# A change to a kernel

A Trainium2 kernel in raw Bass. Each change is traced through the code before it is run; then its result is given, and at the end why.

## The inputs

From the reference program:

~~~python
D_MODEL = 1024
BATCH = 1
SEQ = 512
DEPTH = 2
GRID_W = 64
CTX_LEN = 256
N_MIXERS = 2
RMS_EPS = 1e-6
RW_HEAD = 64
RW_WIDTH = D_MODEL
RW_HEADS = RW_WIDTH // RW_HEAD
W_LORA = 64
A_LORA = 64
RW_IN_COLS = 4 * RW_WIDTH + 2 * (W_LORA + A_LORA)
RW_MIX_COLS = 3 * RW_WIDTH + 2 * (W_LORA + A_LORA)
GN_EPS = 64e-5
DA_HEADS = 8
DA_HEAD = 64
DA_VHEAD = 2 * DA_HEAD
DA_QW = DA_HEADS * 2 * DA_HEAD
DA_VW = DA_HEADS * DA_VHEAD
DA_GW = DA_VW
DA_IN_COLS = 2 * DA_QW + DA_VW + DA_GW
SUBLN_EPS = 1e-5
ROPE_THETA = 10000.0
ROPE_FREQS = DA_HEAD // 4
Q_BLOCK = 128
N_A = (DEPTH + 1) // 2
N_B = DEPTH // 2
HEAD_DIM = 64
N_HEADS_MOBA = 6
N_HEADS_DIL = 6
N_HEADS_MEM = 4
D_MOBA = N_HEADS_MOBA * HEAD_DIM
D_DIL = N_HEADS_DIL * HEAD_DIM
D_MEM = N_HEADS_MEM * HEAD_DIM
D_MIX = D_MOBA + D_DIL + D_MEM
D_IN = 4 * D_MOBA + 4 * D_DIL + 2 * D_MEM
N_MEM = 256
MOBA_BLOCK = 256
MOBA_TOPK = 3
MOBA_Q_CHUNK = 32
DIL_PATTERNS = ((128, 1), (512, 4), (2048, 16))
EPS = 1e-6
def setup_inputs(seed=0):
    out = dict(first_inputs(seed))
    for name, value in second_inputs(seed + 1).items():
        if name != "x":
            out[name + "_2"] = value
    return out
def setup_inputs(seed=0):
    import zlib
    import numpy as np
    out = dict(_drawn_inputs(seed))
    spreads = {}
    factors = {'norm_g': 6.221,
     'rw_w2': 8.0,
     'rw_a0': 7.242,
     'rw_a2': 7.408,
     'rw_gn_g': 45.395,
     'rw_gn_b': 42.481,
     'da_qn': 8.0,
     'da_kn': 8.0,
     'da_lam': 8.0,
     'da_subln': 64.0,
     'mem_2': 2.775,
     'norm_g_2': 8.0,
     'mem_norm_g_2': 25.204,
     'qk_g_2': 8.0}
    for name, (base, spread) in spreads.items():
        noise = np.random.default_rng([zlib.crc32(name.encode()), seed]).standard_normal(out[name].shape)
        drawn = base * np.exp(spread * noise) if base else spread * noise
        out[name] = jnp.asarray(drawn.astype(out[name].dtype))
    for name, factor in factors.items():
        out[name] = (out[name] * factor).astype(out[name].dtype)
    return out
~~~

## The kernel

This version passes the check below. Parts that the changes do not touch are left out, as marked.

~~~python
from collections import Counter, namedtuple
from contextlib import ExitStack
import math
import numpy as np
import concourse.bass as bass
from concourse import mybir
ALU = mybir.AluOpType
ACT = mybir.ActivationFunctionType
F32 = mybir.dt.float32
F32R = mybir.dt.float32r
AX = mybir.AxisListType
NCTX, NLAT, NT = 256, 512, 768
SBUF_BASE, SBUF_BYTES = 16512, 212832
# ... lines 14 to 18 left out
for _name, _w in (("cs", 16), ("ada_b", 48), ("norm_g", 16), ("mu", 26), ("kk", 8), ("ka", 8), ("rk", 8),
                  ("gn_g", 8), ("gn_b", 8), ("a0", 16), ("w0", 16), ("qn", 1), ("kn", 1), ("subln", 1), ("ng2", 16),
# ... lines 21 to 57 left out
        before, upto = (s < q, s <= q) if d == 0 else (s > q, s >= q)
# ... lines 59 to 89 left out
NAMES = (
# ... lines 91 to 104 left out
    "nr_sq nr_mul nr_rq nr_rk nr_sin nr_cos nr_sum tok_t tok_c "
    "sc_mm sm_max sm_neg sm_exp sm_df tr_mm tr_a tr_v pv_mm pv_c pv_sq pv_n at_y yt_hi yt_lo x1_in mem_in out"
# ... lines 107 to 136 left out
        self.at = Counter()
        self.top = 0
        self.psum = ctx.enter_context(nc.psum_tensor("ps", [128, 8, 512], F32))
# ... lines 140 to 175 left out
class Weights:
    def __init__(self, K, c, name, plan):
        self.K, self.plan = K, plan
# ... lines 179 to 197 left out
    def split_hi(self, e, n):
        if n < len(self.plan):
# ... lines 200 to 202 left out
            e.activation(self.hi[:, n % 2], self.raw[:, n % 3], ACT.Copy).then_inc(self.K.s.w_hi, 1)
# ... lines 204 to 208 left out
def product_pe(K, e, W, n, x, cols, banks, free, ready=None):
# ... lines 210 to 234 left out
        for n, a, b, bank in parts:
# ... lines 236 to 247 left out
class Rstd:
    def __init__(self, K, name, times, sums=True):
        self.K = K
# ... lines 251 to 262 left out
    def act(self, e, i, m, r, eps, n):
# ... lines 264 to 268 left out
        e.activation(r, r, ACT.Exp, scale=-0.5).then_inc(self.exp, 1)
# ... lines 270 to 290 left out
class Norm:
    def __init__(self, K, c, name, tag, x, W, streams, A, B, hT, n, own, banks, like=None):
        s = K.s
        self.K, self.x, self.W, self.streams, self.A, self.B, self.hT, self.n, self.own = (
            K, x, W, streams, A, B, hT, n, own)
# ... lines 296 to 336 left out
    def act_root(self, e):
        e.wait_ge(self.ss, self.ss0 + 8)
        for j in range(len(self.cols)):
# ... lines 340 to 343 left out
            e.activation(r, r, ACT.Exp, scale=-0.5).then_inc(self.rs.exp, 1)
# ... lines 345 to 356 left out
    def act_modulate(self, e):
        for k in range(9):
# ... lines 359 to 364 left out
            if k != 1:
                z = max(k - 1, 0)
                e.wait_ge(self.K.s.nx_add, self.add0 + z + 1)
                e.activation(self.hT[0][:, z, 0:self.W], self.x[:, z, :], ACT.Copy).then_inc(self.hi, 1)
    def act_tail(self, e):
        e.wait_ge(self.ss, self.ss0 + 8)
        for j in range(len(self.cols)):
# ... lines 372 to 376 left out
            e.activation(r, r, ACT.Exp, scale=-0.5).then_inc(self.rs.exp, 1)
        for k in range(9):
            if k:
# ... lines 380 to 383 left out
                e.activation(self.hT[0][:, k - 1, 0:self.W], self.place(k - 1), ACT.Copy).then_inc(self.hi, 1)
# ... lines 385 to 390 left out
    def dve_tail(self, e, before=lambda: None):
# ... lines 392 to 416 left out
        self.K, self.layer, self.ring, self.mrow = K, layer, ring, mrow
# ... lines 418 to 439 left out
        K = self.K
# ... lines 441 to 444 left out
        K, AB = self.K, self.K.AB[:, self.layer]
# ... lines 446 to 452 left out
class Early(Modulation):
# ... lines 454 to 468 left out
    def act_row(self, e, c):
# ... lines 470 to 472 left out
        e.activation(self.mrow[:, c % 2, :], self.acc(c), ACT.Copy).then_inc(self.K.s.mod_row, 1)
    def pe_turn(self, e, c):
        K = self.K
# ... lines 476 to 484 left out
class Tiled(Modulation):
# ... lines 486 to 490 left out
    def act_row(self, e, c, src):
        e.wait_ge(self.K.s.mod_mm, self.mm0 + 4 * c + 4)
        e.activation(self.mrow[:, :], src, ACT.Copy).then_inc(self.K.s.mod_row, 1)
# ... lines 494 to 499 left out
class Mix:
    def __init__(self, K, c):
        self.K, T = K, K.T
# ... lines 503 to 534 left out
        K = self.K
# ... lines 536 to 544 left out
    def act_mix(self, e, n, m, mucol, dst, gp=None, bonus=0):
        K, s, i = self.K, self.K.s, m % 2
# ... lines 547 to 549 left out
        def sink(j, a, b):
# ... lines 551 to 553 left out
            elif j == 0:
                e.wait_ge(s.pad_zero, 6)
            o = 1 if a == 0 else 2
            e.activation(pad[:, a + o:b + o], K.psum[:, (2 * n + j) % 4, 0:b - a], ACT.Copy).then_inc(s.evac_a, 1)
# ... lines 558 to 565 left out
        for (a, b), o in zip(self.cols, (0, 1)):
            e.activation(dst[:, a:b], pad[:, a + o + 1:b + o + 1], ACT.Copy,
                         scale=self.omu[:, 0, mucol:mucol + 1]).then_inc(s.mix_own, 1)
    def dve_mix(self, e, n, m, mucol, dst):
        K, s, i = self.K, self.K.s, m % 2
# ... lines 571 to 594 left out
        K, s = self.K, self.K.s
# ... lines 596 to 621 left out
    @staticmethod
# ... lines 623 to 633 left out
        K, s = self.K, self.K.s
# ... lines 635 to 643 left out
        K, s = self.K, self.K.s
# ... lines 645 to 673 left out
        K, s = self.K, self.K.s
# ... lines 675 to 682 left out
    def act_post(self, e, gp):
        K, s, S9 = self.K, self.K.s, self.s9[gp % 2]
# ... lines 685 to 691 left out
        e.activation(S9[:, 7, :], k[:, :], ACT.Copy, scale=kk).then_inc(s.kk_raw, 1)
# ... lines 693 to 700 left out
        for d in range(2):
            e.wait_ge(s.cum_v, 3 * gp + 1 + 2 * d)
            K.exp_ln(e)
            e.activation(self.inverse(d), self.before(d)[0], ACT.Exp, scale=DECAY).then_inc(s.dec_a, 1)
            e.wait_ge(s.dec_a, 4 * gp + 2 * d + 1)
            e.activation(self.er[:, d], self.er[:, d], ACT.Exp, scale=-DECAY).then_inc(s.dec_a, 1)
        yield
        for x, (a, b) in enumerate(self.HALVES):
            for d in range(2):
                e.wait_ge(s.la_mm, 4 * gp + 2 * x + d + 1)
                K.table[0] = "sig"
                e.activation(S9[:, 3 * d, a:b], K.psum[:, 4 + d, 0:b - a], ACT.Sigmoid,
                             bias=K.Q("a0", 8 * d + gp, 1)).then_inc(s.a_sig, 1)
# ... lines 714 to 723 left out
    @staticmethod
# ... lines 725 to 727 left out
        K, s, u = self.K, self.K.s, gp % 2
# ... lines 729 to 734 left out
        K, s, u = self.K, self.K.s, gp % 2
# ... lines 736 to 797 left out
        K, s = self.K, self.K.s
# ... lines 799 to 822 left out
        K, s, u = self.K, self.K.s, gp % 2
# ... lines 824 to 827 left out
        K, s = self.K, self.K.s
# ... lines 829 to 853 left out
    def act_last(self, e):
        K, s, S9 = self.K, self.K.s, self.s9[1]
# ... lines 856 to 861 left out
        e.activation(S9[:, 7, :], k[:, :], ACT.Copy, scale=kk).then_inc(s.kk_raw, 1)
# ... lines 863 to 869 left out
        for d in range(2):
            e.wait_ge(s.cum_v, 22 + 2 * d)
            K.exp_ln(e)
            e.activation(self.inverse(d), self.before(d)[0], ACT.Exp, scale=DECAY).then_inc(s.dec_a, 1)
            e.wait_ge(s.dec_a, 29 + 2 * d)
            e.activation(self.er[:, d], self.er[:, d], ACT.Exp, scale=-DECAY).then_inc(s.dec_a, 1)
            yield
        for x, (a, b) in enumerate(self.HALVES):
            for d in range(2):
                e.wait_ge(s.la_mm, 28 + 2 * x + d + 1)
                K.table[0] = "sig"
                e.activation(S9[:, 3 * d, a:b], K.psum[:, 4 + d, 0:b - a], ACT.Sigmoid,
                             bias=K.Q("a0", 8 * d + 7, 1)).then_inc(s.a_sig, 1)
# ... lines 883 to 890 left out
        K, s, S9, k = self.K, self.K.s, self.s9[1], self.kb[1]
# ... lines 892 to 955 left out
        K, s = self.K, self.K.s
# ... lines 957 to 978 left out
        K = self.K
# ... lines 980 to 990 left out
        K, s = self.K, self.K.s
# ... lines 992 to 1006 left out
        K, s = self.K, self.K.s
# ... lines 1008 to 1033 left out
        K, s = self.K, self.K.s
# ... lines 1035 to 1053 left out
    def pool(self, e, fill):
# ... lines 1055 to 1060 left out
        for i in range(2):
            for cc in (0, 257, 770):
                e.memset(self.pads[i][:, cc:cc + 1], 0.0).then_inc(s.pad_zero, 1)
# ... lines 1064 to 1079 left out
class Scan:
    def __init__(self, K, c, mix):
        self.K = K
# ... lines 1083 to 1100 left out
        self.S = K.sb(c, "S", [2, 4, 64])
# ... lines 1102 to 1114 left out
        self.use, self.pp_use, self.ro_use, self.turn_use = [], {}, {}, {}
        n = Counter()
        for u in range(24):
            if self.turn(u) is not None:
                self.turn_use[u] = len(self.use)
                self.use.append((s.mod_out, self.mod.out0 + self.turn(u) + 1))
            self.pp_use[u] = len(self.use)
            for sem in (s.pp_a, s.pp_a, s.pp_v, s.pp_v):
                n[sem] += 1
                self.use.append((sem, n[sem]))
            for gp in self.read_with(u):
                self.ro_use[gp] = len(self.use)
                n[s.pp_v] += 1
                self.use.append((s.pp_v, n[s.pp_v]))
                self.use.append((s.ra_m, self.rs.done(2 * gp + 1)))
        self.iv = [(s.iv_mm0, s.iv_a0, s.iv_v0), (s.iv_mm1, s.iv_a1, s.iv_v1)]
    @staticmethod
    def turn(u):
        return u // 2 - 2 if u in range(4, 15, 2) else None
    @staticmethod
    def chunks(u):
        return range(2 * u - 4, 2 * u - 2) if 2 <= u < 14 else ()
    @staticmethod
# ... lines 1138 to 1140 left out
    @staticmethod
# ... lines 1142 to 1154 left out
        K, s, w, g, i = self.K, self.K.s, u % 2, u // 6, 6 - 2 * (u % 4)
# ... lines 1156 to 1175 left out
    def free(self, e, i):
        if i:
            e.wait_ge(*self.use[i - 1])
    def pe_prepare(self, e, u):
        K, s, ps, w = self.K, self.K.s, self.K.psum, u % 3
# ... lines 1181 to 1225 left out
    @staticmethod
    def both(d):
        return slice(d, d + 2)
    def act_prepare(self, e, u):
        s, ps, w, i = self.K.s, self.K.psum, u % 3, self.pp_use[u]
        both = ps[:, 0:2, :].rearrange("x k n -> x (k n)")
        if u >= 3:
            e.wait_ge(*self.iv_at(u - 3, mm=16))
        elif u == 2:
            e.wait_ge(s.st_sp, 96)
        e.wait_ge(s.pp_mm, i + 1)
        e.activation(self.BK[w][:, 2:4].rearrange("x n t -> x (n t)"), both, ACT.Copy).then_inc(s.pp_a, 1)
        yield
        e.wait_ge(s.pp_mm, i + 2)
        e.activation(self.vax[w][:].rearrange("x k q j t -> x (k q j t)"), both, ACT.Copy).then_inc(s.pp_a, 1)
# ... lines 1241 to 1250 left out
        s, ps, w, i = self.K.s, self.K.psum, u % 3, self.pp_use[u]
# ... lines 1252 to 1310 left out
    def pe_level(self, e, u, l, b):
        K, ps = self.K, self.K.psum
# ... lines 1313 to 1317 left out
        for d, q in QUADS:
            for c, h in TILES:
# ... lines 1320 to 1322 left out
                elif b == "p":
# ... lines 1324 to 1330 left out
        ps = self.K.psum
# ... lines 1332 to 1346 left out
    def pe_invert(self, e, u):
        K, s, ps, w = self.K, self.K.s, self.K.psum, u % 3
        x, mm = 2 + 2 * (u % 2), self.iv[u % 2][0]
        e.wait_ge(*self.use[self.pp_use[u] + 2])
# ... lines 1351 to 1379 left out
        e.wait_ge(*self.use[self.pp_use[u] + 1])
        e.wait_ge(*self.use[self.pp_use[u] + 3])
# ... lines 1382 to 1409 left out
        for d, c in QUADS:
            for p, j in TILES:
                e.matmul(ps[half(j), 6 + p, self.place(u, d, c)], self.vax[w][half(p), 0, 2 * d + c, j, :],
                         self.V[half(p), c, 0, blk64(2 * d + j)], start=(d, c) == (0, 0), stop=False,
                         skip_group_check=True)
            for p, j in TILES:
                m = e.matmul(ps[half(j), 6 + p, blk64(4 + 2 * d + c)], self.V[half(p), c, 1, blk64(2 * d + j)],
                             self.vax[w][half(p), 0, 2 * d + c, j, :], start=False, stop=False, skip_group_check=True)
        m.then_inc(mm, 1)
        yield
    def act_invert(self, e, u):
        s, ps = self.K.s, self.K.psum
# ... lines 1422 to 1427 left out
        e.activation(self.D1.rearrange("x q j t -> x (q j t)"), ps[:, x, :], ACT.Copy).then_inc(a, 1)
# ... lines 1429 to 1432 left out
        elif u == 1:
            e.wait_ge(s.st_sp, 96)
        for l in range(1, 5):
            e.wait_ge(*self.iv_at(u, mm=2 * l + 2))
            e.activation(self.DE[u % 2][:, 1 - l % 2, :, 0:256], banks[:, :, 0:256], ACT.Copy).then_inc(a, 1)
            yield
            e.wait_ge(*self.iv_at(u, mm=2 * l + 3))
            e.activation(self.DE[u % 2][:, 1 - l % 2, :, 256:512], banks[:, :, 256:512], ACT.Copy).then_inc(a, 1)
# ... lines 1441 to 1447 left out
        e.activation(self.E6[:, :, :], banks[:, :, 0:256], ACT.Copy).then_inc(a, 1)
# ... lines 1449 to 1452 left out
        e.activation(self.Z[:, :, :], banks, ACT.Copy).then_inc(a, 1)
# ... lines 1454 to 1457 left out
    def dve_invert(self, e, u):
        s, ps, w = self.K.s, self.K.psum, u % 3
# ... lines 1460 to 1471 left out
        for l in range(1, 6):
# ... lines 1473 to 1478 left out
            elif l == 1:
# ... lines 1480 to 1508 left out
    def pe_chain(self, e, u):
        s, ps = self.K.s, self.K.psum
        S = self.S
        e.wait_ge(*self.iv_at(u, mm=16))
        e.wait_ge(*self.iv_at(u, v=8))
        for h in range(2):
# ... lines 1515 to 1520 left out
            for d, p in QUADS:
                c = h if d == 0 else 1 - h
                for j in range(2):
                    e.matmul(ps[half(j), 6 + p, blk64(4 + 2 * d + c)], self.QG[half(j), u % 2, c, 1, 2 * p + d, :],
                             S[half(j), sc, 2 * p + d, :], start=False, stop=False, skip_group_check=True)
            for d, p in QUADS:
                c = h if d == 0 else 1 - h
                for j in range(2):
                    m = e.matmul(ps[half(j), 6 + p, self.place(u, d, c)], S[half(j), sc, 2 * p + d, :],
                                 self.QG[half(j), u % 2, c, 0, 2 * p + d, :], start=False, stop=h == 1,
                                 skip_group_check=True)
# ... lines 1532 to 1534 left out
        s, ps, S = self.K.s, self.K.psum, self.S
# ... lines 1536 to 1550 left out
    def dve_output(self, e, u):
# ... lines 1552 to 1555 left out
        if self.first(u, 0):
            if u == 0:
                e.wait_ge(self.mix.st_out[1], 384)
            if u >= 12 and u % 6 == 0:
                e.wait_ge(*self.use[self.ro_use[2 * (u // 6 - 2) + 1]])
# ... lines 1561 to 1570 left out
        K, s = self.K, self.K.s
# ... lines 1572 to 1588 left out
    def act_readout(self, e, gp):
        K, s = self.K, self.K.s
# ... lines 1591 to 1594 left out
        e.wait_ge(*self.use[i])
# ... lines 1596 to 1601 left out
        for j, (a, b) in enumerate(self.cols):
# ... lines 1603 to 1606 left out
            e.activation(rr[:, a:b], rr[:, a:b], ACT.Exp, scale=-0.5).then_inc(self.rs.exp, 1)
        yield
    def dve_readout(self, e, gp):
        K, s = self.K, self.K.s
# ... lines 1611 to 1627 left out
        K, s = self.K, self.K.s
# ... lines 1629 to 1689 left out
        K, s = self.K, self.K.s
# ... lines 1691 to 1721 left out
class Mid:
    def __init__(self, K, c, W, scan):
        self.K, self.W, self.scan, self.mod = K, W, scan, scan.mod
# ... lines 1725 to 1744 left out
        K, s, scan = self.K, self.K.s, self.scan
# ... lines 1746 to 1761 left out
    def pool(self, e):
        K, s = self.K, self.K.s
# ... lines 1764 to 1767 left out
        for k in range(6):
# ... lines 1769 to 1771 left out
            elif k == 3:
# ... lines 1773 to 1792 left out
    def act(self, e):
        K, s, rs = self.K, self.K.s, self.scan.rs
# ... lines 1795 to 1798 left out
        def high(a, b):
            for k in range(a, b):
                e.wait_ge(y_in[k % 4], 16 * (k // 4 + 1))
                e.activation(self.yT[0][:, k, :], self.yr[k % 4][:, :], ACT.Copy).then_inc(s.y_hi, 1)
        high(0, 4)
        for gp, (o, sq, rr, src, bg), bank in self.pairs():
# ... lines 1805 to 1809 left out
        for gp, (o, sq, rr, src, bg), bank in self.pairs():
            for j, (a, b) in enumerate(self.cols):
# ... lines 1812 to 1816 left out
                e.activation(rr[:, a:b], rr[:, a:b], ACT.Exp, scale=-0.5).then_inc(rs.exp, 1)
        for gp, (o, sq, rr, src, bg), bank in self.pairs():
            e.wait_ge(s.ro_v, 3 * gp - 15)
            e.activation(self.yT[0][:, gp, :], o, ACT.Copy).then_inc(s.y_hi, 1)
# ... lines 1821 to 1829 left out
        K, s, rs = self.K, self.K.s, self.scan.rs
        for gp, (o, sq, rr, src, bg), bank in self.pairs():
# ... lines 1832 to 1838 left out
        for gp, (o, sq, rr, src, bg), bank in self.pairs():
            for j, (a, b) in enumerate(self.cols):
                rs.dve_first(e, 2 * gp + j, K.psum[:, bank + j, 0:b - a], sq[:, a:b], rr[:, a:b], 64e-5, 64.0)
        for gp, (o, sq, rr, src, bg), bank in self.pairs():
# ... lines 1843 to 1865 left out
    @staticmethod
    def bank(k, j):
        return 2 + 2 * (k % 3) + j
    def pe_part(self, e, k, q0, q1):
        K, s, W = self.K, self.K.s, self.W
        (hi, lo), wh, wl = self.yT, W.hi[:, k % 2], W.lo[:, k % 2]
        e.wait_ge(s.w_lo, W.lo0 + k + 1)
        for j, (a, b) in enumerate(self.cols):
# ... lines 1874 to 1876 left out
            for q in range(q0, q1):
                if k == 0 and j == 0 and q < 6:
                    e.wait_ge(s.y_lo, q + 1)
                elif k == 0 and j == 0:
# ... lines 1881 to 1887 left out
        K, s = self.K, self.K.s
        e.wait_ge(s.ch_o, 24)
        for gp, (o, sq, rr, src, bg), bank in self.pairs():
# ... lines 1891 to 1895 left out
        for gp, (o, sq, rr, src, bg), bank in self.pairs():
# ... lines 1897 to 1910 left out
class Diff:
    def __init__(self, K, c, W, hT, x2, norm):
        self.K, self.W, self.hT, self.x2, self.norm = K, W, hT, x2, norm
        two = lambda name, cols: [K.sb(c, f"{name}{i}", cols) for i in range(2)]
# ... lines 1915 to 1922 left out
        self.st = [K.sb(c, f"st{i}", [8]) for i in range(3)]
        self.aT = two("aT", [6, 512])
# ... lines 1925 to 1927 left out
        self.c0 = {w: K.count(w, n) for w, n in (
            ("nr_sq", 24), ("nr_mul", 8), ("nr_rq", 512), ("nr_rk", 512), ("nr_sin", 16), ("nr_cos", 16), ("nr_sum", 16),
            ("tok_t", 16), ("tok_c", 16), ("sc_mm", 64), ("sm_max", 64), ("sm_neg", 64), ("sm_exp", 64),
            ("sm_df", 128), ("tr_mm", 64), ("tr_a", 32), ("tr_v", 32), ("pv_mm", 8), ("pv_c", 8), ("pv_sq", 8),
            ("pv_n", 8), ("at_y", 8), ("yt_hi", 8), ("yt_lo", 8))}
        self.use = []
        s = K.s
        for h in range(8):
            E = lambda i: (s.evac_a, self.ea0 + 6 * h + i)
            M = lambda i: (s.ra_m, self.ra.done(3 * h + i))
            t = lambda i: (s.tok_c, 2 * h + i)
            self.use += [E(1), E(2), M(0), E(3), E(4), M(1), M(2), E(5), E(6), t(1), t(2)]
        self.cols = {512: [(256, 768)], NT: spans(NT)}
    def take(self, e, i):
        if i >= 3:
            e.wait_ge(*self.use[i - 3])
# ... lines 1944 to 1949 left out
        K, s, psum = self.K, self.K.s, self.K.psum
# ... lines 1951 to 1962 left out
        bank = self.take(e, i + 2)
        for qt in range(4):
# ... lines 1965 to 1993 left out
    def act_project(self, e, h):
        K, s, psum = self.K, self.K.s, self.K.psum
        n, i, b = 8 + 4 * h, 11 * h, h % 2
        ev = self.ea0 + 6 * h
        def evac(out, bank, block, j):
            e.wait_ge(s.prod, self.W.prod(block, j))
            e.activation(out, psum[:, bank, 0:out.shape[-1]], ACT.Copy).then_inc(s.evac_a, 1)
        def square_evac(out, sq, bank, block, j, col):
# ... lines 2002 to 2004 left out
            e.activation(out, m, ACT.Copy, scale=col).then_inc(s.evac_a, 1)
# ... lines 2006 to 2021 left out
        if h >= 2:
            e.wait_ge(s.sm_exp, 8 * (h - 1))
# ... lines 2024 to 2039 left out
        if h >= 2:
            e.wait_ge(s.at_y, h - 1)
        e.wait_ge(s.prod, self.W.prod(n + 3, 0))
        K.table[0] = "silu"
# ... lines 2044 to 2053 left out
    def dve_project(self, e, h):
        K, s, psum = self.K, self.K.s, self.K.psum
# ... lines 2056 to 2082 left out
        for j, (a, c) in enumerate(self.cols[NT]):
            self.ra.dve_rest(e, 3 * h + 1 + j, self.sq[1][:, a:c], self.R[1][:, a:c], 64.0)
        yield
        yield
        turned(k[:, 256:768], 1)
        scaled(k, self.R[1], 1, 2)
        yield
        if h >= 2:
            e.wait_ge(s.pv_mm, h - 1)
        for j, (a, c) in enumerate(((0, 4), (4, 6))):
            e.wait_ge(s.tok_t, 2 * h + j + 1)
            e.tensor_copy(self.vb[b][:, a:c, :], psum[:, (i + 9 + j) % 3, 0:128 * (c - a)].rearrange(
                "p (n c) -> p n c", c=128)).then_inc(s.tok_c, 1)
        yield
    def pool_project(self, e, h):
        s, b, n = self.K.s, h % 2, 8 + 4 * h
        q, k, cos = self.qb[b], self.kb[b], self.ac[:, 0:512]
        def turned(buf, z):
            e.wait_ge(*self.exchanged(h, z))
            e.tensor_tensor(buf, buf, cos, ALU.mult).then_inc(s.nr_cos, 1)
        if h:
            self.W.split_lo(e, n + 1)
        yield
        yield
        self.W.split_lo(e, n + 2)
        yield
        yield
        yield
        turned(q[:, :], 0)
        self.W.split_lo(e, n + 3)
        yield
        yield
        yield
        turned(k[:, 256:768], 1)
# ... lines 2117 to 2135 stand in the diff
                e.wait_ge(s.sm_df, 4 * z + 4)
                if qt == 0 and h:
                    e.wait_ge(s.rb_m, self.rb.done(h - 1))
                elif qt:
                    e.wait_ge(s.tr_v, z)
            else:
                e.wait_ge(s.tr_a, z + 1)
            for n in range(n0, n1):
                m = e.transpose(psum[:, 3, 128 * (n - n0):128 * (n - n0) + 128],
                                self.p[0][z % 3][:, 128 * n:128 * n + 128], K.ident)
            m.then_inc(s.tr_mm, 1)
        e.wait_ge(s.nr_mul, h + 1)
        scores(0)
        yield
        if h:
            self.pe_end(e, h - 1)
        scores(1)
        yield
        for qt in range(4):
            if qt:
                turn(qt - 1, 4, 6)
            if qt < 2:
# ... lines 2158 to 2166 stand in the diff
        for n in range(6):
# ... lines 2168 to 2173 stand in the diff
        self.rb.pe(e, h, K.psum[:, 3, :], K.ones, self.sq[2][:, :])
    def act_attend(self, e, h):
        K, s, psum, b = self.K, self.K.s, self.K.psum, h % 2
        def scores(qt):
            z = 4 * h + qt
            st = self.st[z % 3]
            for cc in range(2):
                K.exp_ln(e)
# ... lines 2182 to 2189 stand in the diff
        if h:
            self.act_end(e, h - 1)
        scores(1)
        yield
        for qt in range(4):
            if qt < 2:
                scores(qt + 2)
            yield
            if qt == 0 and h >= 2:
                e.wait_ge(s.pv_mm, h - 1)
            e.wait_ge(s.tr_mm, 2 * (4 * h + qt) + 1)
            e.activation(self.aT[b][:, 0:4, 128 * qt:128 * qt + 128],
                         psum[:, 3, :].rearrange("p (n c) -> p n c", c=128), ACT.Copy).then_inc(s.tr_a, 1)
# ... lines 2203 to 2209 stand in the diff
        e.activation(self.sq[2][:, :], self.x2[:, h, :], ACT.Square).then_inc(s.pv_sq, 1)
        yield
    def act_end(self, e, h):
        self.rb.act(e, h, self.K.psum[:, 3, :], self.R[2][:, :], 1e-5, 128.0)
    def dve_attend(self, e, h):
        K, s, psum, b = self.K, self.K.s, self.K.psum, h % 2
        def scores(qt):
            z = 4 * h + qt
# ... lines 2218 to 2226 stand in the diff
                                ALU.mult, ALU.mult).then_inc(s.sm_neg, 1)
        def differ(qt):
            z = 4 * h + qt
            st, p0, p1 = self.st[z % 3], self.p[0][z % 3], self.p[1][z % 3]
            e.wait_ge(s.sm_exp, 2 * z + 2)
            e.reciprocal(st[:, 4:6], st[:, 2:4]).then_inc(s.sm_df, 1)
            e.wait_ge(s.sm_df, 4 * z + 1)
            e.tensor_scalar(st[:, 5:6], st[:, 5:6], K.sm[:, 67:68], None, ALU.mult).then_inc(s.sm_df, 1)
            e.wait_ge(s.sm_df, 4 * z + 2)
            e.tensor_scalar(p1[:, :], p1[:, :], st[:, 5:6], None, ALU.mult).then_inc(s.sm_df, 1)
            e.wait_ge(s.sm_df, 4 * z + 3)
            e.scalar_tensor_tensor(out=p0[:, :], in0=p0[:, :], scalar=st[:, 4:5], in1=p1[:, :], op0=ALU.mult,
                                   op1=ALU.add).then_inc(s.sm_df, 1)
        def turn(qt):
            z = 4 * h + qt
            e.wait_ge(s.tr_mm, 2 * z + 2)
            e.tensor_copy(self.aT[b][:, 4:6, 128 * qt:128 * qt + 128],
                          psum[:, 3, 0:256].rearrange("p (n c) -> p n c", c=128)).then_inc(s.tr_v, 1)
        scores(0)
        yield
        if h:
            self.dve_sums(e, h - 1)
        scores(1)
        yield
        for qt in range(4):
            if qt == 1 and h >= 2:
                e.wait_ge(s.pv_mm, h - 1)
            differ(qt)
            if qt:
                turn(qt - 1)
            if qt == 0 and h:
                self.dve_end(e, h - 1)
            if qt < 2:
                scores(qt + 2)
# ... lines 2261 to 2266 left out
    def dve_end(self, e, h):
        K, s = self.K, self.K.s
        self.rb.dve_rest(e, h, self.sq[2][:, :], self.R[2][:, :], 128.0)
        e.wait_ge(s.rb_r, self.rb.done(h))
        e.scalar_tensor_tensor(out=self.x2[:, h, :], in0=self.x2[:, h, :], scalar=K.sm[:, 68:69],
# ... lines 2272 to 2279 left out
    def pool_end(self, e, h):
# ... lines 2281 to 2283 left out
        e.tensor_tensor(self.x2[:, h, :], self.x2[:, h, :], self.gb[h % 2][:, :], ALU.mult).then_inc(s.at_y, 1)
    def act_split(self, e, h):
        s = self.K.s
        e.wait_ge(s.prod, self.W.used(39))
        e.wait_ge(s.at_y, h + 1)
        e.activation(self.hT[0][:, h, 0:512], self.x2[:, h, :], ACT.Copy).then_inc(s.yt_hi, 1)
    def pool_split(self, e, h):
        s = self.K.s
        e.wait_ge(s.yt_hi, h + 1)
        e.tensor_tensor(self.hT[1][:, h, 0:512], self.x2[:, h, :], self.hT[0][:, h, 0:512].bitcast(F32),
# ... lines 2294 to 2306 left out
        K, s = self.K, self.K.s
# ... lines 2308 to 2315 left out
        K, s = self.K, self.K.s
        self.together(lambda h: self.pe_project(e, h), lambda h: self.pe_attend(e, h), lambda h: self.pe_end(e, h),
                      lambda h: None)
    def act(self, e):
        K, s = self.K, self.K.s
        e.wait_ge(s.lam_v, 4)
        K.exp_ln(e)
        e.activation(K.sm[:, 64:66], K.sm[:, 64:66], ACT.Exp).then_inc(s.lam_e, 1)
        self.together(lambda h: self.act_project(e, h), lambda h: self.act_attend(e, h), lambda h: self.act_end(e, h),
                      lambda h: self.act_split(e, h))
    def dve(self, e):
        K, s = self.K, self.K.s
        sm, lv = K.sm, K.Q("lam")
        for i in range(2):
# ... lines 2330 to 2334 left out
            e.reduce_sum(sm[:, 64 + i:65 + i], sm[:, 0:64], AX.X).then_inc(s.lam_v, 1)
# ... lines 2336 to 2350 left out
class Second:
    def __init__(self, K, c, W, x2, diff):
        self.K, self.W, self.x2, self.diff = K, W, x2, diff
        two = lambda name, cols: [K.sb(c, f"{name}{i}", cols) for i in range(2)]
# ... lines 2355 to 2358 left out
        with ExitStack() as cl:
            self.mem = [K.sb(cl, "mem0", [8, 256], at=diff.end), K.sb(cl, "mem1", [8, 256])]
            for l in range(2):
                A = lambda k, s, l=l: K.Q("ng2", 8 * l + k, 1)
                Am = lambda k, s, l=l: K.Q("mng2", 8 * l + k, 1)
                self.nx.append(Norm(K, cl, "nx", "n", x2, 512, [(0, 512, 0)], A, None, self.hT, 3, False, (6,),
# ... lines 2365 to 2368 left out
        self.aT = [K.sb(c, f"aTc{i}", [4, 512]) for i in range(3)]
# ... lines 2370 to 2376 left out
        self.st = [K.sb(c, f"stc{i}", [8]) for i in range(4)]
# ... lines 2378 to 2380 left out
        self.c0 = {w: K.count(w, n) for w, n in (
            ("nr_sq", 32), ("nr_mul", self.scaled(16)), ("nr_rq", 768), ("nr_rk", 768), ("nr_sin", 24), ("nr_cos", 24), ("nr_sum", 24),
            ("tok_t", 16), ("tok_c", 16), ("sc_mm", 128), ("sm_max", 128), ("sm_neg", 128), ("sm_exp", 128),
            ("sm_df", 256), ("tr_mm", 128), ("tr_a", 64), ("tr_v", 64), ("pv_mm", 16), ("at_y", 16), ("yt_hi", 16),
            ("yt_lo", 16))}
        self.use, self.use0 = [], []
        s = K.s
        for P in range(16):
            self.use0.append(len(self.use))
            E = lambda i: (s.evac_a, self.ea0 + 4 * P + i)
            M = lambda i: (s.ra_m, self.ra.done(2 * P + i))
            self.use += [E(1), E(2), M(0), E(3), M(1), E(4), (s.tok_c, self.c0["tok_c"] + P + 1)]
    @staticmethod
    def kind(P):
        return min(P % 8 // 3, 2)
    @staticmethod
    def turned(P):
        return 12 * (P // 8) + 2 * min(P % 8, 6)
    @staticmethod
# ... lines 2400 to 2403 left out
    def take(self, e, i):
        if i >= 3:
            e.wait_ge(*self.use[i - 3])
# ... lines 2407 to 2409 left out
    def wide(self, P):
        return 512 if self.kind(P) < 2 else 256
    def pe_project(self, e, P):
        K, s, psum, o = self.K, self.K.s, self.K.psum, self.c0
        n, i, b, w, t = self.block(P), self.use0[P], P % 2, self.wide(P), self.kind(P) < 2
# ... lines 2415 to 2428 left out
        bank = self.take(e, i + 2)
        if self.kind(P) == 1:
# ... lines 2431 to 2451 left out
        bank = self.take(e, i + 6)
# ... lines 2453 to 2457 left out
    def roots(self, P):
        if self.kind(P) == 1:
            return self.sq[0][:, :], self.R[0][:, :], 512
        return self.mq[:, :], self.rq[P % 2][:, :], 8
    def act_project(self, e, P):
        K, s, psum, o = self.K, self.K.s, self.K.psum, self.c0
        n, i, b, w, t = self.block(P), self.use0[P], P % 2, self.wide(P), self.kind(P) < 2
        def evac(out, use, z):
            e.wait_ge(s.prod, self.W.prod(n + z, 0))
            e.activation(out, psum[:, use % 3, 0:out.shape[-1]], ACT.Copy).then_inc(s.evac_a, 1)
        def square_evac(out, sq, use, z):
            if P and (z or self.kind(P - 1) == 1):
                e.wait_ge(s.nr_mul, o["nr_mul"] + (self.scaled(P) if z else self.scaled(P - 1) + 1))
            elif P:
                e.wait_ge(self.ra.ss, self.ra.ss0 + 2 * P - 1)
            e.wait_ge(s.prod, self.W.prod(n + z, 0))
            m = psum[:, use % 3, 0:out.shape[-1]]
            e.activation(sq, m, ACT.Square).then_inc(s.nr_sq, 1)
            g = 6 * (P // 8) + 2 * self.kind(P) + z
            e.activation(out, m, ACT.Copy, scale=K.sm[:, 72 + g:73 + g] if z and self.kind(P) != 1 else
# ... lines 2478 to 2481 left out
        if P >= 2:
            e.wait_ge(s.sc_mm, o["sc_mm"] + 8 * (P - 1))
            e.wait_ge(s.at_y, o["at_y"] + P - 1)
# ... lines 2485 to 2488 left out
        if P >= 2:
            e.wait_ge(s.sm_exp, o["sm_exp"] + 8 * (P - 1))
# ... lines 2491 to 2504 left out
        K.table[0] = "silu"
# ... lines 2506 to 2516 left out
    def dve_project(self, e, P):
        K, s, psum, o = self.K, self.K.s, self.K.psum, self.c0
        i, b, w, t = self.use0[P], P % 2, self.wide(P), self.kind(P) < 2
        q, k, sin = self.qb[b], self.kb[b], self.bc[:, 512:1024]
        def rstd(z, use):
# ... lines 2522 to 2524 left out
            self.ra.dve_first(e, 2 * P + z, psum[:, use % 3, 0:wr], M, r, 1e-6, 64.0)
# ... lines 2526 to 2529 left out
        def scaled(buf, z):
# ... lines 2531 to 2535 left out
            if z == 0 and self.kind(P) != 1:
# ... lines 2537 to 2556 left out
        if P >= 2:
            e.wait_ge(s.pv_mm, o["pv_mm"] + P - 1)
        e.wait_ge(s.tok_t, o["tok_t"] + P + 1)
        e.tensor_copy(self.vb[b][:, 0:w // 128, :], psum[:, (i + 6) % 3, 0:w].rearrange(
            "p (n c) -> p n c", c=128)).then_inc(s.tok_c, 1)
        yield
    def pool_project(self, e, P):
        s, o, b, w, t, n = self.K.s, self.c0, P % 2, self.wide(P), self.kind(P) < 2, self.block(P)
        q, k, cos = self.qb[b], self.kb[b], self.bc[:, 0:512]
        def turned(buf, z):
            e.wait_ge(*self.exchanged(P, z))
            e.tensor_tensor(buf, buf, cos, ALU.mult).then_inc(s.nr_cos, 1)
        if P % 8:
            self.W.split_lo(e, n + 1)
        yield
        yield
        self.W.split_lo(e, n + 2)
        yield
        yield
        self.W.split_lo(e, n + 3)
        yield
        if t:
            turned(q[:, :], 0)
        yield
        self.W.split_lo(e, n + 4)
        yield
        if t:
            turned(k[:, :], 1)
        yield
    def steps(self, scores, scale, finish):
        scores(0)
        yield
        for z in range(8):
            scale(z)
            if z % 2 == 0 and z < 6:
                scores(z + 2)
            if z:
                finish(z - 1)
            yield
        finish(7)
# ... lines 2597 to 2612 stand in the diff
            e.wait_ge(s.sm_df, o["sm_df"] + 2 * i + 2)
            if i >= 2:
                e.wait_ge(s.tr_a if i % 2 else s.tr_v, o["tr_a" if i % 2 else "tr_v"] + i // 2)
            for y in range(n // 128):
# ... lines 2617 to 2623 stand in the diff
            if P:
                e.wait_ge(s.at_y, o["at_y"] + P)
            nk = 4 if t else 2
            for y in range(nk):
                q0 = 128 * y if t else 0
                for j in range(2):
                    m = e.matmul(psum[64 * j:64 * j + 64, 6, q0:512], v[:, y, 64 * j:64 * j + 64],
                                 self.aT[(2 * P + j) % 3][:, y, q0:512], start=y == 0, stop=y == nk - 1,
                                 skip_group_check=True)
            m.then_inc(s.pv_mm, 1)
        e.wait_ge(s.nr_mul, o["nr_mul"] + self.scaled(P + 1))
        yield from self.steps(scores, lambda z: None, finish)
        values()
    def act_attend(self, e, P):
        K, s, psum, o, b = self.K, self.K.s, self.K.psum, self.c0, P % 2
        def exponent(z):
            i, n = 8 * P + z, self.keys(P, z)
            st, pp = self.st[i % 4], self.pr[i % 4]
            K.exp_ln(e)
# ... lines 2643 to 2649 stand in the diff
            if j:
                e.wait_ge(s.tr_mm, o["tr_mm"] + i + 1)
                if P:
                    e.wait_ge(s.pv_mm, o["pv_mm"] + P)
                e.activation(self.aT[(2 * P + j) % 3][:, 0:n // 128, 128 * qt:128 * qt + 128],
                             psum[:, 7, 0:n].rearrange("p (n c) -> p n c", c=128), ACT.Copy).then_inc(s.tr_a, 1)
        yield from self.steps(lambda z: (exponent(z), exponent(z + 1)), lambda z: None, finish)
        e.wait_ge(s.at_y, o["at_y"] + P + 1)
        if P >= 8:
            e.wait_ge(s.prod, self.W.used(87))
        e.activation(self.yT[0][:, P % 8, :], self.yo[:, :], ACT.Copy).then_inc(s.yt_hi, 1)
    def dve_attend(self, e, P):
        K, s, psum, o = self.K, self.K.s, self.K.psum, self.c0
        kind = self.kind(P)
        def maximum(z):
            i, qt, n = 8 * P + z, z // 2, self.keys(P, z)
            st, pp = self.st[i % 4], self.pr[i % 4]
            if i >= 4:
                e.wait_ge(s.tr_mm, o["tr_mm"] + i - 3)
            e.wait_ge(s.sc_mm, o["sc_mm"] + i + 1)
            if kind < 2:
                w0 = (1024 if kind == 0 else 1536) + 384 - 128 * qt
                e.tensor_tensor_reduce(out=pp[:, 0:n], in0=psum[:, 4 + i % 2, 0:n], in1=self.bc[:, w0:w0 + n],
# ... lines 2673 to 2679 stand in the diff
            else:
                e.wait_ge(s.ra_r, self.ra.done(2 * P))
                e.tensor_scalar(st[:, 1:2], st[:, 0:1], self.rq[P % 2][:, z:z + 1], -1.0, ALU.mult,
                                ALU.mult).then_inc(s.sm_neg, 1)
        def scale(z):
            i, n = 8 * P + z, self.keys(P, z)
            st, pp = self.st[i % 4], self.pr[i % 4]
            e.wait_ge(s.sm_exp, o["sm_exp"] + i + 1)
            e.reciprocal(st[:, 3:4], st[:, 2:3]).then_inc(s.sm_df, 1)
            e.wait_ge(s.sm_df, o["sm_df"] + 2 * i + 1)
            e.tensor_scalar(pp[:, 0:n], pp[:, 0:n], st[:, 3:4], None, ALU.mult).then_inc(s.sm_df, 1)
        def finish(z):
            i, (qt, j), n = 8 * P + z, divmod(z, 2), self.keys(P, z)
            if j == 0:
                e.wait_ge(s.tr_mm, o["tr_mm"] + i + 1)
                if P >= 2:
                    e.wait_ge(s.pv_mm, o["pv_mm"] + P - 1)
                e.tensor_copy(self.aT[(2 * P + j) % 3][:, 0:n // 128, 128 * qt:128 * qt + 128],
                              psum[:, 3, 0:n].rearrange("p (n c) -> p n c", c=128)).then_inc(s.tr_v, 1)
        yield from self.steps(lambda z: (maximum(z), maximum(z + 1)), scale, finish)
        e.wait_ge(s.pv_mm, o["pv_mm"] + P + 1)
        e.wait_ge(s.evac_a, self.ea0 + 4 * P + 4)
        if P:
            e.wait_ge(s.yt_lo, o["yt_lo"] + P)
        e.tensor_tensor(self.yo[:, :], psum[:, 6, :], self.gb[P % 2][:, :], ALU.mult).then_inc(s.at_y, 1)
    def pool_attend(self, e, P):
        s, o = self.K.s, self.c0
        for _ in range(10):
            yield
        e.wait_ge(s.yt_hi, o["yt_hi"] + P + 1)
        e.tensor_tensor(self.yT[1][:, P % 8, :], self.yo[:, :], self.yT[0][:, P % 8, :].bitcast(F32),
                        ALU.subtract).then_inc(s.yt_lo, 1)
    def together(self, l, project, attend):
        run(project(8 * l))
        for P in range(8 * l, 8 * l + 7):
# ... lines 2715 to 2720 left out
    def pe_out(self, e, l):
        K, s = self.K, self.K.s
        y, lo0, ev = self.from_y(l)
        e.wait_ge(s.tok_c, self.c0["tok_c"] + 8 * l + 8)
# ... lines 2725 to 2757 left out
    def dve_out(self, e, l):
        K, s = self.K, self.K.s
# ... lines 2760 to 2765 left out
        for k in range(8):
            e.wait_ge(s.prod, self.W.prod(80 + 40 * l + k, 0))
            if l < 0:
                e.scalar_tensor_tensor(out=self.x2[:, k, :], in0=K.psum[:, k % 2, :], scalar=K.modc[:, 1, 16 + k, 0:1],
                                       in1=self.x2[:, k, :], op0=ALU.mult, op1=ALU.add).then_inc(s.evac_v, 1)
            else:
                e.tensor_tensor(self.x2[:, k, :], K.psum[:, k % 2, :], self.x2[:, k, :],
# ... lines 2773 to 2789 left out
    def sp(self, e):
        K, s = self.K, self.K.s
        e.wait_ge(s.yt_lo, self.diff.c0["yt_lo"] + 8)
        e.dma_start(self.x2[:, :, :], K.T["x1"][:, :, 256:768]).then_inc(s.x1_in, 16)
# ... lines 2794 to 2802 left out
        for k in range(8):
            e.wait_ge(s.evac_v, self.ev0 + 9 + k)
            e.dma_start(K.T["out"][:, k, :], self.x2[:, k, :]).then_inc(s.out, 16)
# ... lines 2806 to 2833 left out
def build(nc, T):
    with ExitStack() as ctx:
        K = Place(nc, ctx, T)
# ... lines 2837 to 2844 left out
        for l in range(2):
            for pi in range(8):
                kind = min(pi // 3, 2)
                if kind < 2:
                    plan += [(T["w_in2"][l, 12 * kind + pi - 3 * kind + 3 * z], 1) for z in range(4)]
# ... lines 2850 to 2855 left out
        x2 = K.sb(ctx, "x2", [8, 512], at=SBUF_BYTES - 16384)
# ... lines 2857 to 2860 left out
        with ExitStack() as c:
            diff = Diff(K, c, W, hT, x2, mid.norm)
            assert K.top <= low - 2 * 24576
        second = Second(K, ctx, W, x2, diff)
# ... lines 2865 to 2910 left out
def kernel(**inputs):
# ... lines 2912 to 2915 left out
    I = {k: _np.asarray(v) for k, v in inputs.items()}
# ... lines 2917 to 2940 left out
    put("a0", _np.concatenate([cols(I["rw_a0"][0, d]) for d in range(2)], axis=1))
    put("w0", _np.concatenate([cols(I["rw_w0"][0, d]) for d in range(2)], axis=1))
    two = lambda v: _np.tile(v, 2)[:, None]
# ... lines 2944 to 2968 left out
    for k, a in arrays.items():
        a = _np.ascontiguousarray(a)
        feed["in_" + k] = a
        T[k] = nc.dram_tensor("in_" + k, a.shape, _mybir.dt.float32, kind="ExternalInput").ap()
    for k, shape in (("str", (8, 6, 128, 9, 128)), ("bg", (8, 128, 2, 768)),
                     ("y", (128, 8, 768))):
        T[k] = nc.dram_tensor("s_" + k + "_dram", shape, _mybir.dt.float32, kind="Internal").ap()
    T["x1"] = nc.dram_tensor("x1s", (128, 8, 768), _mybir.dt.float32, kind="Internal").ap()
    T["out"] = nc.dram_tensor("out_x", (128, 8, 512), _mybir.dt.float32, kind="ExternalOutput").ap()
# ... lines 2978 to 2981 left out
~~~

## The check

Each version is built for the chip and then run in the instruction-level simulator with its race detector on. The run must end, and the outputs must be finite and agree with the reference within bounds. A version can fail by a data race, a semaphore race, a deadlock, NaN or inf, wrong values, a read of memory that it has not written, or a refusal by the build. The simulator fills memory that was never written with NaN and refuses most reads of bytes that still belong to an earlier tile.

## Change 1, to the kernel above

~~~diff
--- before.py
+++ after.py
@@ -2117,19 +2117,43 @@
         self.W.split_lo(e, n + 4)
         yield
         yield
+    def scored(self, h, qt, cc):
+        if self.spare(h, qt):
+            return self.K.psum[:, 0:3, :].rearrange("p a n -> p (a n)")[:, 768 * cc:768 * cc + 768]
+        return self.K.psum[:, 4 + 2 * cc:6 + 2 * cc, :].rearrange("p a n -> p (a n)")[:, 0:768]
+    @staticmethod
+    def spare(h, qt):
+        return h == 7 and qt % 2 == 1
     def pe_attend(self, e, h):
         K, s, psum, b = self.K, self.K.s, self.K.psum, h % 2
         q, k, v = self.qb[b], self.kb[b], self.vb[b]
         def scores(qt):
             z = 4 * h + qt
+            if self.spare(h, qt) and qt == 1:
+                for use in self.use[-3:]:
+                    e.wait_ge(*use)
             for cc in range(2):
-                if z:
+                if h == 7 and qt >= 2:
+                    e.wait_ge(s.sm_exp, 2 * z - 3 + cc)
+                elif z and not self.spare(h, qt):
                     e.wait_ge(s.sm_exp, 2 * z - 1 + cc)
-                for a0, a1 in ((0, 512), (512, 768)):
-                    m = e.matmul(psum[:, 4 + 2 * cc + a0 // 512, 0:a1 - a0],
-                                 q[64 * cc:64 * cc + 64, 128 * qt:128 * qt + 128], k[64 * cc:64 * cc + 64, a0:a1],
-                                 start=True, stop=True)
+                out = self.scored(h, qt, cc)
+                for a0, a1 in ((0, 256), (256, 768)) if self.spare(h, qt) and cc else ((0, 512), (512, 768)):
+                    m = e.matmul(out[:, a0:a1], q[64 * cc:64 * cc + 64, 128 * qt:128 * qt + 128],
+                                 k[64 * cc:64 * cc + 64, a0:a1], start=True, stop=True)
                 m.then_inc(s.sc_mm, 1)
+        def values(qt):
+            z = 4 * h + qt
+            e.wait_ge(s.tr_a, z + 1)
+            e.wait_ge(s.tr_v, z + 1)
+            e.wait_ge(s.tok_c, 2 * h + 2)
+            if qt == 0:
+                e.wait_ge(s.sm_exp, 2 * z + 2)
+            out = self.last_values()[:, qt // 2, 128 * (qt % 2):128 * (qt % 2) + 128]
+            for n in range(6):
+                m = e.matmul(out, v[:, n, :], self.aT[b][:, n, 128 * qt:128 * qt + 128], start=n == 0, stop=n == 5)
+            if qt == 3:
+                m.then_inc(s.pv_mm, 1)
         def turn(qt, n0, n1):
             z = 4 * h + qt
             if n0 == 0:
@@ -2158,9 +2182,15 @@
                 scores(qt + 2)
             yield
             turn(qt, 0, 4)
+            if h == 7 and qt:
+                values(qt - 1)
             yield
         turn(3, 4, 6)
         yield
+        if h == 7:
+            values(3)
+            yield
+            return
         e.wait_ge(s.tr_a, 4 * h + 4)
         e.wait_ge(s.tr_v, 4 * h + 4)
         e.wait_ge(s.tok_c, 2 * h + 2)
@@ -2168,6 +2198,8 @@
             m = e.matmul(psum[:, 3, :], v[:, n, :], self.aT[b][:, n, :], start=n == 0, stop=n == 5)
         m.then_inc(s.pv_mm, 1)
         yield
+    def last_values(self):
+        return self.K.psum[:, 5:8:2, 256:512]
     def pe_end(self, e, h):
         K, s = self.K, self.K.s
         e.wait_ge(s.pv_sq, h + 1)
@@ -2182,8 +2214,7 @@
                 if z >= 3:
                     e.wait_ge(s.tr_mm, 2 * (z - 2))
                 e.wait_ge(s.sm_neg, 2 * z + cc + 1)
-                e.activation(self.p[cc][z % 3][:, :],
-                             psum[:, 4 + 2 * cc:6 + 2 * cc, :].rearrange("p a n -> p (a n)")[:, 0:768], ACT.Exp,
+                e.activation(self.p[cc][z % 3][:, :], self.scored(h, qt, cc), ACT.Exp,
                              scale=self.rq[b][:, 2 * qt + cc:2 * qt + cc + 1], bias=st[:, cc:cc + 1], accum_out=st[:, 2 + cc:3 + cc]).then_inc(s.sm_exp, 1)
         scores(0)
         yield
@@ -2203,7 +2234,11 @@
             yield
         yield
         e.wait_ge(s.pv_mm, h + 1)
-        e.activation(self.x2[:, h, :], psum[:, 3, :], ACT.Copy).then_inc(s.pv_c, 1)
+        if h == 7:
+            e.activation(self.x2[:, h, :].rearrange("p (a n) -> p a n", a=2), self.last_values(),
+                         ACT.Copy).then_inc(s.pv_c, 1)
+        else:
+            e.activation(self.x2[:, h, :], psum[:, 3, :], ACT.Copy).then_inc(s.pv_c, 1)
         e.wait_ge(s.pv_c, h + 1)
         if h:
             e.wait_ge(s.pv_n, h)
@@ -2218,9 +2253,7 @@
             st = self.st[z % 3]
             for cc in range(2):
                 e.wait_ge(s.sc_mm, 2 * z + cc + 1)
-                e.reduce_max(st[:, cc:cc + 1],
-                             psum[:, 4 + 2 * cc:6 + 2 * cc, :].rearrange("p a n -> p (a n)")[:, 0:768],
-                             AX.X).then_inc(s.sm_max, 1)
+                e.reduce_max(st[:, cc:cc + 1], self.scored(h, qt, cc), AX.X).then_inc(s.sm_max, 1)
                 e.wait_ge(s.sm_max, 2 * z + cc + 1)
                 e.wait_ge(s.ra_r, self.ra.done(3 * h))
                 e.tensor_scalar(st[:, cc:cc + 1], st[:, cc:cc + 1], self.rq[b][:, 2 * qt + cc:2 * qt + cc + 1], -1.0,
@@ -2597,16 +2630,24 @@
         yield
     def keys(self, P, z):
         return 128 * (z // 2 + 1) if self.kind(P) < 2 else 256
+    @staticmethod
+    def score_bank(P, z):
+        return (0 if P % 8 == 7 and z // 2 % 2 else 4) + z % 2
     def pe_attend(self, e, P):
         K, s, psum, o, b = self.K, self.K.s, self.K.psum, self.c0, P % 2
         q, k, v, t = self.qb[b], self.kb[b], self.vb[b], self.kind(P) < 2
         def scores(z):
             i, qt, n = 8 * P + z, z // 2, self.keys(P, z)
-            if i:
+            if P % 8 == 7 and z == 2:
+                for use in self.use[self.use0[P] + 4:self.use0[P] + 7]:
+                    e.wait_ge(*use)
+            elif P % 8 == 7 and z:
+                e.wait_ge(s.sm_exp, o["sm_exp"] + i - 2)
+            elif i:
                 taken = s.sm_max if self.kind((i - 1) // 8) < 2 else s.sm_exp
                 e.wait_ge(taken, o["sm_exp"] + i)
             for j in range(2):
-                e.matmul(psum[:, 4 + j, 0:n], q[64 * j:64 * j + 64, 128 * qt:128 * qt + 128],
+                e.matmul(psum[:, self.score_bank(P, z + j), 0:n], q[64 * j:64 * j + 64, 128 * qt:128 * qt + 128],
                          k[64 * j:64 * j + 64, 0:n], start=True, stop=True).then_inc(s.sc_mm, 1)
         def finish(z):
             i, n = 8 * P + z, self.keys(P, z)
@@ -2617,7 +2658,25 @@
                 m = e.transpose(psum[:, 7 if i % 2 else 3, 128 * y:128 * y + 128],
                                 self.pr[i % 4][:, 128 * y:128 * y + 128], K.ident)
             m.then_inc(s.tr_mm, 1)
+            if P % 8 == 7 and z % 2 and z > 1:
+                last_values(z // 2 - 1)
+        def last_values(qt):
+            e.wait_ge(s.tr_a, o["tr_a"] + 4 * P + qt + 1)
+            e.wait_ge(s.tr_v, o["tr_v"] + 4 * P + qt + 1)
+            if qt == 0:
+                e.wait_ge(s.tok_c, o["tok_c"] + P + 1)
+                e.wait_ge(s.at_y, o["at_y"] + P)
+            for y in range(2):
+                for j in range(2):
+                    m = e.matmul(psum[64 * j:64 * j + 64, 6, 128 * qt:128 * qt + 128], v[:, y, 64 * j:64 * j + 64],
+                                 self.aT[(2 * P + j) % 3][:, y, 128 * qt:128 * qt + 128], start=y == 0, stop=y == 1,
+                                 skip_group_check=True)
+            if qt == 3:
+                m.then_inc(s.pv_mm, 1)
         def values():
+            if P % 8 == 7:
+                last_values(3)
+                return
             e.wait_ge(s.tr_a, o["tr_a"] + 4 * P + 4)
             e.wait_ge(s.tr_v, o["tr_v"] + 4 * P + 4)
             e.wait_ge(s.tok_c, o["tok_c"] + P + 1)
@@ -2643,7 +2702,7 @@
             e.wait_ge(s.sm_neg, o["sm_neg"] + i + 1)
             if i >= 4:
                 e.wait_ge(s.tr_mm, o["tr_mm"] + i - 3)
-            e.activation(pp[:, 0:n], pp[:, 0:n] if self.kind(P) < 2 else psum[:, 4 + i % 2, 0:n], ACT.Exp,
+            e.activation(pp[:, 0:n], pp[:, 0:n] if self.kind(P) < 2 else psum[:, self.score_bank(P, z), 0:n], ACT.Exp,
                          scale=0.125 if self.kind(P) == 1 else self.rq[b][:, z:z + 1], bias=st[:, 1:2], accum_out=st[:, 2:3]).then_inc(s.sm_exp, 1)
         def finish(z):
             i, (qt, j), n = 8 * P + z, divmod(z, 2), self.keys(P, z)
@@ -2673,7 +2732,7 @@
                                        scale=1.0, scalar=-3.0e38, op0=ALU.add, op1=ALU.max,
                                        accum_out=st[:, 0:1]).then_inc(s.sm_max, 1)
             else:
-                e.reduce_max(st[:, 0:1], psum[:, 4 + i % 2, 0:n], AX.X).then_inc(s.sm_max, 1)
+                e.reduce_max(st[:, 0:1], psum[:, self.score_bank(P, z), 0:n], AX.X).then_inc(s.sm_max, 1)
             e.wait_ge(s.sm_max, o["sm_max"] + i + 1)
             if kind == 1:
                 e.tensor_scalar(st[:, 1:2], st[:, 0:1], -0.125, None, ALU.mult).then_inc(s.sm_neg, 1)
~~~

### Trace

1. Hunks in order.
 - Diff gains `scored` and `spare`. For h=7 and odd qt the scores move from banks 4-7 to banks 0-2, at flat columns 768*cc to 768*cc+768.
 - Diff `scores` on PE gets new waits on `use[-3:]` and `sm_exp`, and a different column split.
 - A new `values(qt)` writes columns 256:512 of banks 5 and 7, and `pv_mm` is raised once, at qt=3.
 - PE calls `values` inside the loop and returns early for h=7.
 - The ACT exponent and the DVE maximum read through `scored`. ACT's `pv_c` copy reads `last_values()`.
 - Second gains `score_bank`: for P%8==7 and odd qt it gives banks 0 and 1. Its waits change, and `last_values(qt)` writes bank 6 in quarters.

2. Do the old tenants leave banks 0-2 before Diff's qt=1? Each head has 11 uses, so the last three of 88 are indices 85, 86, 87, on banks 1, 2, 0. They are E(6), t(1), t(2). PE waits on all three before `scores(1)`. Older tenants were already waited for by `take`. Closed.

3. Are the Diff score waits sufficient from one buffer to the next? For h=7, z=28 to 31.
 - qt=0 waits `sm_exp` 55+cc, the old form.
 - qt=1 needs only the tenants of step 2.
 - qt=2 (z=30) waits 57 and 58, the two exponents of z=28, which last read banks 4-7.
 - qt=3 (z=31) waits 59 and 60, those of z=29, which read banks 0-2.
 The exponent follows the maximum through `sm_neg`, so DVE's read is covered as well.

4. Are the matmul pieces legal? For cc=0 the pieces are flat 0:512 (bank 0) and 512:768 (bank 1, columns 0:256). For cc=1 they are 768:1024 (bank 1, columns 256:512) and 1024:1536 (bank 2). Each stays in one bank and holds at most 512 fp32 values. Every group is one matmul with start and stop, so clearing the bits of bank 1 destroys no open sum.

5. What orders the halves of bank 1 between engines? PE does cc=0, and its last matmul raises `sc_mm` to 2z+1, which is 59 for z=29. DVE waits exactly that: `e.wait_ge(s.sc_mm, 2 * z + cc + 1)`. It then runs `reduce_max` over flat 0:768, that is bank 0 and columns 0:256 of bank 1.
 PE meanwhile goes to cc=1. For z=29 the first condition needs qt>=2 and the `elif` needs `not self.spare`, so there is no wait. PE writes bank 1, columns 256:512, immediately. No semaphore orders that write against DVE's read of bank 1.
 For z=31, cc=1 waits `sm_exp` 60, which concerns z=29. It says nothing about the read of z=31, cc=0.
 The bytes are disjoint, but the bank and all four quadrants are the same. The Trainium skill's PSUM page says that a TensorE write and a VectorE read on one bank and quadrant at once raise PSUM_COLLISION, even at disjoint columns.

6. Was this present before? The old code gave cc=0 banks 4 and 5 and cc=1 banks 6 and 7, so the two never met. The new layout brings a second pair together: ACT's exponent of cc=0 reads bank 1 after `sm_neg` 2z+1, while DVE's maximum of cc=1 reads bank 1 after `sc_mm` 2z+2. Nothing orders these two reads either, and the same page counts reads against reads.

7. Do values share banks 5 and 7 unsafely with scores? `values(0)` writes bank 5, columns 256:384, at PE's qt=1. It waits `sm_exp` 58 for z=28. The scores of z=30 were issued earlier and also occupy bank 5, columns 0:256. `values(0)` waits `tr_a` 29. On ACT that copy comes after `scores(2)`, both exponents of z=30, and the Trainium skill calls ACT's queue strict FIFO. Those exponents need DVE's maxima. So the readers of bank 5 have gone. `values(1)` waits `tr_a` 30, later still. Scores of z=31 are in banks 0-2. The `sm_exp` 58 wait guards columns that do not overlap in bytes, so it guards at bank level; bank 1 has no such guard.

8. Is there a cycle in Diff? `values(qt-1)` needs `tr_v` 28+qt, which `turn(qt,0,4)` has just waited for. It also needs `tr_a` for qt-1. That copy waits for `tr_mm` of the first transposes, raised one iteration earlier, and stands behind exponents whose scores PE has issued. `values(3)` follows `turn(3,4,6)` and waits for 32 of each, as the old block did. DVE's last turn stands in lines left out. The old block's three waits all reappear in `values`, and `pv_mm` reaches 8.

9. Is the copy for h=7 right? `psum[:, 5:8:2, 256:512]` takes banks 5 and 7, shape [128, 2, 256]. `x2[:, 7, :]` is viewed as [128, 2, 256]. Quarter qt lands at half qt//2, offset 128*(qt%2), so order is kept. Bank 3 is left free for `pe_end`.

10. Second, P=7 and 15, kind 2, n=256.
 - z=2 waits on `use0+4` to `use0+6`, three consecutive uses, so banks 0-2 are clear.
 - z=4 waits `sm_exp` i-2, the exponents of z=0 and 1 (banks 4, 5).
 - z=6 waits for those of z=2 and 3 (banks 0, 1).
 - z=0 keeps the full wait.
 Here j=0 and j=1 take different banks, so step 5's clash does not recur.

11. Second's values: `finish(3)`, `finish(5)` and `finish(7)` call quarters 0, 1 and 2, then `values()` does quarter 3. Quarter 0 needs ACT `finish(1)` and DVE `finish(0)`, both reached after scores that PE issued before. Quarters 1 and 2 follow likewise. In bank 6 each quarter runs y=0 with start for both halves, then y=1. The halves are different quadrants, and no group is open when the next starts. DVE reads only after `pv_mm` P+1, raised once.

12. Later tenants of banks 0-2: PE passes its last transposes only after `sm_df` of the last tiles, hence after their exponents. The interleaving in lines 2715-2720 is left out, and nothing is assumed of it.

13. Weighing. Arithmetic, indices, counts and progress hold. The fault is bank 1 in Diff, h=7, qt=1 and 3: PE's cc=1 write beside DVE's cc=0 read, with no ordering on any schedule, met first at z=29. A check that goes by bytes alone would let it through, and `act_invert` reading two column halves of the same banks at separate counts leaves some room for that. The forecast is a data race in the form of a PSUM bank conflict.

Verdict before the run: it fails with a data race (chance of passing: 37 in 100).

### Result

The version failed with a data race.

~~~text
PsumBankConflict: PSUM bank conflict (core 0): PE WRITE(ps) and the earlier PE WRITE(ps) both use PSUM bank 1, partitions 0-31, and nothing orders them: the earlier instruction is PE instruction #12795 and engine PE is only synchronized with PE instructions through #12788. PSUM collision: two Tensor Engine matmuls from different row tiles (stationary operands at SBUF partitions 0 and 64, tiling mode 64x128) write the same PSUM bank quadrant (partitions 0-127 and 0-127) without ordering. The PE array runs different row tiles of one tiling mode concurrently; on trn2 this is NRT error 1004 (PSUM_COLLISION) at 4 or more fp32 columns per matmul and silently wrong sums at 1-2 columns.
Prior Instruction I-25174 :  PE Matmult out=[dt.float32@ps_set+512:[[4096, 128], [1, 256]]] in=[dt.float32@kb1_139_set+512:[[768, 64], [1, 256]], dt.float32@qb1_137_set+128:[[512, 64], [1, 128]]] start_tensor_calc=True stop_tensor_calc=True tile_size=(64, 128) tile_position=(0, 0)  update:S[sc_mm]++1
Current Instruction I-25175 :  PE Matmult out=[dt.float32@ps_set+768:[[4096, 128], [1, 256]]] in=[dt.float32@kb1_139_set+49152:[[768, 64], [1, 256]], dt.float32@qb1_137_set+32896:[[512, 64], [1, 128]]] start_tensor_calc=True stop_tensor_calc=True tile_size=(64, 128) tile_position=(64, 0) 
~~~

## Trying a fix

Both instructions are matmuls of Diff's `scores(1)` at h=7, z=29. The prior one writes columns 512:768 for cc=0 from row tile (0, 0); the current one writes columns 768:1024 for cc=1 from row tile (64, 0). Both ranges are bank 1. Step 4 passed these pieces, and step 5 found only the DVE side of the missing order. The new `scored` splits bank 1 between the halves, while `elif z and not self.spare(h, qt)` removes the wait. Each cc=1 write needs the exponent of its own cc=0, count 2z+1, which follows both readers of that half. At z=31 cc=0 has the same slip: 59 leaves the exponent of z=29, cc=1 reading bank 1, so 60 is needed. Three banks hold exactly two 768-column rows, so waits are the cure.

~~~diff
--- before.py
+++ after.py
@@ -2134,7 +2134,9 @@
                     e.wait_ge(*use)
             for cc in range(2):
-                if h == 7 and qt >= 2:
+                if self.spare(h, qt):
+                    e.wait_ge(s.sm_exp, 2 * z + 1 if cc else 2 * z - 2)
+                elif h == 7 and qt >= 2:
                     e.wait_ge(s.sm_exp, 2 * z - 3 + cc)
-                elif z and not self.spare(h, qt):
+                elif z:
                     e.wait_ge(s.sm_exp, 2 * z - 1 + cc)
                 out = self.scored(h, qt, cc)
~~~

The waits are 56 and 59 at z=29, then 60 and 63 at z=31. They order both row tiles and all readers of bank 1. The exponent of cc=0 needs only the cc=0 matmuls, its DVE maximum and transposes issued earlier, so no printed cycle appears. The left-out interleaving in `together` and a second fault hidden in banks 5, 6 or 7 are the remaining risks; both look modest. Chance of passing: 82 in 100.

The patched version passed the check.

The pass confirms the order inside bank 1 at z=29. The only message printed is for z=29; that z=31 needed 63 as well follows from the printed lines. No chip ran either version. The patch cures the fault but gives up overlap of cc=1's matmuls with cc=0's readers. "so 60 is needed" is false: before `scores(3)`, `turn(0, 4, 6)` waits `tr_a` 29, raised after z=30's exponents. The try also names the removed wait beside the split of bank 1, but that wait would not have ordered the pair: at z=29, cc=1 it was for 58, an exponent of z=28.

## Why change 1 failed

The deciding rule stands in the Trainium skill's PSUM page and in the message: matmuls from different row tiles of one tiling mode may not write one bank and quadrant without ordering. Disjoint columns and one queue do not help. On a chip the harm is real: at 256 columns per matmul that page gives error 1004. The former layout kept cc=0 in banks 4-5 and cc=1 in banks 6-7.

The trace in hindsight. The forecast named the right bank and outcome, but another pair: step 5 took PE's cc=1 write against DVE's cc=0 read, while the check stopped at two PE writes. Step 4 listed the two bank 1 pieces and never compared row tiles 0 and 64. Step 13 gives "PE's cc=1 write beside DVE's cc=0 read" as the fault, which leaves out the pair that the check reported; its z=29 is right. Step 3 is false where it says "qt=1 needs only the tenants of step 2": the cc=1 write also has to come after its own cc=0 in bank 1. The DVE and ACT overlaps of steps 5 and 6 follow from the PSUM page, but no run reported them; in the patched version the wait on cc=0's exponent orders both. For z=31 step 3's 59 is enough for cc=0, given the wait for `tr_a` 29, but its 60 does not order cc=1 behind its own cc=0. The patched version keeps the change's Second code as it was, so its pass bears on steps 10 and 11 within the simulator.

To carry over. When a change packs matmul outputs tighter in PSUM, compare the operands' start partitions of each two matmuls that share a bank and quadrant: different row tiles of one tiling mode, with nothing that makes the second wait for the first, can collide even at disjoint columns and on the same queue.
